# Vector-engine tail of the attention output projection: which query-block halves are added inside the pair loop and which after it

A Trainium2 kernel in raw Bass, reviewed for correctness before it was run.

## The reference

~~~python
import math
import jax, jax.numpy as jnp
from jax import lax
import numpy as np
D_MODEL = 1024
BATCH = 1
SEQ = 1024
DEPTH = 2
CHUNK = 64
N_MIXERS = 2
N_SB_LAYERS = (DEPTH + 1) // 2
N_CV_LAYERS = DEPTH // 2
SB_HEADS = 16
SB_HEAD_DIM = D_MODEL // SB_HEADS
Q_BLOCK = 128
CONV_WIDTH = 31
N_EXPERTS = 16
N_GROUPS = 4
EXPERTS_PER_GROUP = N_EXPERTS // N_GROUPS
TOP_K = 2
D_EXPERT = 512
EXPERT_BLOCK = 256
NORM_EPS = 1e-6
kernel_name = "hybrid_stickbreak_conformer_groupmoe"
def rms_norm(x, g):
    xf = x.astype(jnp.float32)
    y = xf * lax.rsqrt(jnp.mean(xf * xf, axis=-1, keepdims=True) + NORM_EPS)
    return (y * g.astype(jnp.float32)).astype(x.dtype)
def layer_norm(x, g, b):
    xf = x.astype(jnp.float32)
    mu = jnp.mean(xf, axis=-1, keepdims=True)
    var = jnp.mean(jnp.square(xf - mu), axis=-1, keepdims=True)
    y = (xf - mu) * lax.rsqrt(var + NORM_EPS) * g.astype(jnp.float32) + b.astype(jnp.float32)
    return y.astype(x.dtype)
def modulate(h, shift, scale):
    return h * (1 + scale[:, None, :]) + shift[:, None, :]
def stick_breaking_attention(q, k, v):
    S = q.shape[2]
    inv_sqrt_d = 1.0 / math.sqrt(q.shape[-1])
    outs = []
    for qb in range(S // Q_BLOCK):
        q0, q1 = qb * Q_BLOCK, (qb + 1) * Q_BLOCK
        qi = q[:, :, q0:q1]
        kj = k[:, :, :q1]
        vj = v[:, :, :q1]
        z = jnp.einsum('bhqd,bhkd->bhqk', qi, kj).astype(jnp.float32) * inv_sqrt_d
        t_idx = q0 + jnp.arange(Q_BLOCK)[:, None]
        s_idx = jnp.arange(q1)[None, :]
        mask = s_idx < t_idx
        log_beta = jax.nn.log_sigmoid(z)
        log_1m_beta = jnp.where(mask, jax.nn.log_sigmoid(-z), 0.0)
        acc = lax.cumsum(log_1m_beta, axis=3, reverse=True) - log_1m_beta
        a = jnp.where(mask, jnp.exp(log_beta + acc), 0.0)
        outs.append(jnp.einsum('bhqk,bhkd->bhqd', a.astype(v.dtype), vj))
    return jnp.concatenate(outs, axis=2)
def stick_breaking_mixer(h, w_qkv, w_o):
    B, S, D = h.shape
    qkv = (h @ w_qkv).reshape(B, S, 3, SB_HEADS, SB_HEAD_DIM)
    q = qkv[:, :, 0].transpose(0, 2, 1, 3)
    k = qkv[:, :, 1].transpose(0, 2, 1, 3)
    v = qkv[:, :, 2].transpose(0, 2, 1, 3)
    o = stick_breaking_attention(q, k, v).transpose(0, 2, 1, 3).reshape(B, S, D)
    return o @ w_o
def conformer_conv_module(h, w_in, b_in, w_dw, b_dw, ln_g, ln_b, w_out, b_out):
    D = h.shape[-1]
    u = h @ w_in + b_in
    u = u[..., :D] * jax.nn.sigmoid(u[..., D:])
    u = lax.conv_general_dilated(
        u, w_dw[:, None, :].astype(u.dtype),
        window_strides=(1,), padding=[(CONV_WIDTH - 1, 0)],
        dimension_numbers=('NWC', 'WIO', 'NWC'), feature_group_count=D) + b_dw
    u = jax.nn.silu(layer_norm(u, ln_g, ln_b))
    return u @ w_out + b_out
def route(hf, w_router, b_router):
    T = hf.shape[0]
    scores = jax.nn.sigmoid((hf @ w_router).astype(jnp.float32))
    sel = scores + b_router.astype(jnp.float32)
    sel_g = sel.reshape(T, N_GROUPS, EXPERTS_PER_GROUP)
    group_score = jnp.sum(lax.top_k(sel_g, TOP_K)[0], axis=-1)
    g = jnp.argmax(group_score, axis=-1)
    in_group = jnp.take_along_axis(sel_g, g[:, None, None], axis=1)[:, 0]
    _, local = lax.top_k(in_group, TOP_K)
    idx = g[:, None] * EXPERTS_PER_GROUP + local
    w = jnp.take_along_axis(scores, idx, axis=1)
    w = w / jnp.sum(w, axis=-1, keepdims=True)
    return idx.astype(jnp.int32), w
def moe_ffn(h, w_router, b_router, w_gate, w_up, w_down):
    B, S, D = h.shape
    T = B * S
    TK = T * TOP_K
    hf = h.reshape(T, D)
    idx, wts = route(hf, w_router, b_router)
    flat_e = idx.reshape(-1)
    flat_tok = jnp.repeat(jnp.arange(T, dtype=jnp.int32), TOP_K)
    flat_w = wts.reshape(-1)
    counts = jax.ops.segment_sum(jnp.ones((TK,), jnp.int32), flat_e, num_segments=N_EXPERTS)
    padded = (counts + EXPERT_BLOCK - 1) // EXPERT_BLOCK * EXPERT_BLOCK
    pad_end = jnp.cumsum(padded)
    pad_start = pad_end - padded
    start = jnp.cumsum(counts) - counts
    order = jnp.argsort(flat_e)
    se = flat_e[order]
    dest = pad_start[se] + (jnp.arange(TK, dtype=jnp.int32) - start[se])
    n_rows = TK + N_EXPERTS * EXPERT_BLOCK
    n_blk = n_rows // EXPERT_BLOCK
    row_tok = jnp.full((n_rows,), T, jnp.int32).at[dest].set(flat_tok[order])
    row_w = jnp.zeros((n_rows,), jnp.float32).at[dest].set(flat_w[order])
    blk_e = jnp.minimum(jnp.searchsorted(pad_end, jnp.arange(n_blk) * EXPERT_BLOCK, side='right'),
                        N_EXPERTS - 1).astype(jnp.int32)
    h_pad = jnp.concatenate([hf, jnp.zeros((1, D), hf.dtype)], axis=0)
    xb = h_pad[row_tok].reshape(n_blk, EXPERT_BLOCK, D)
    def expert_block(args):
        xe, e = args
        return (jax.nn.silu(xe @ w_gate[e]) * (xe @ w_up[e])) @ w_down[e]
    yb = lax.map(expert_block, (xb, blk_e)).reshape(n_rows, D)
    y = jnp.zeros((T + 1, D), yb.dtype).at[row_tok].add(yb * row_w[:, None].astype(yb.dtype))
    return y[:T].reshape(B, S, D)
def setup_inputs(seed: int = 0) -> dict:
    key = jax.random.key(seed)
    ks = jax.random.split(key, 24)
    D, F, E = D_MODEL, D_EXPERT, N_EXPERTS
    nrm = lambda k, shape, s: jax.random.normal(k, shape, jnp.float32) * s
    return {
        "x": nrm(ks[0], (BATCH, SEQ, D), 1.0),
        "c": nrm(ks[1], (BATCH, D), 1.0),
        "norm1_g": 1.0 + nrm(ks[2], (DEPTH, D), 0.02),
        "norm2_g": 1.0 + nrm(ks[3], (DEPTH, D), 0.02),
        "w_ada": nrm(ks[4], (DEPTH, D, 6 * D), 0.5 * D ** -0.5),
        "b_ada": nrm(ks[5], (DEPTH, 6 * D), 0.02),
        "sb_w_qkv": nrm(ks[6], (N_SB_LAYERS, D, 3 * D), D ** -0.5),
        "sb_w_o": nrm(ks[7], (N_SB_LAYERS, D, D), D ** -0.5),
        "cv_w_in": nrm(ks[8], (N_CV_LAYERS, D, 2 * D), D ** -0.5),
        "cv_b_in": nrm(ks[9], (N_CV_LAYERS, 2 * D), 0.02),
        "cv_w_dw": nrm(ks[10], (N_CV_LAYERS, CONV_WIDTH, D), CONV_WIDTH ** -0.5),
        "cv_b_dw": nrm(ks[11], (N_CV_LAYERS, D), 0.02),
        "cv_ln_g": 1.0 + nrm(ks[12], (N_CV_LAYERS, D), 0.02),
        "cv_ln_b": nrm(ks[13], (N_CV_LAYERS, D), 0.02),
        "cv_w_out": nrm(ks[14], (N_CV_LAYERS, D, D), D ** -0.5),
        "cv_b_out": nrm(ks[15], (N_CV_LAYERS, D), 0.02),
        "w_router": nrm(ks[16], (D, E), D ** -0.5),
        "b_router": nrm(ks[17], (E,), 0.01),
        "moe_w_gate": nrm(ks[18], (DEPTH, E, D, F), D ** -0.5),
        "moe_w_up": nrm(ks[19], (DEPTH, E, D, F), D ** -0.5),
        "moe_w_down": nrm(ks[20], (DEPTH, E, F, D), F ** -0.5),
        "final_g": 1.0 + nrm(ks[21], (D,), 0.02),
    }
def reference(x, c, norm1_g, norm2_g, w_ada, b_ada, sb_w_qkv, sb_w_o,
              cv_w_in, cv_b_in, cv_w_dw, cv_b_dw, cv_ln_g, cv_ln_b, cv_w_out, cv_b_out,
              w_router, b_router, moe_w_gate, moe_w_up, moe_w_down, final_g):
    cond = jax.nn.silu(c)
    for layer in range(DEPTH):
        mod = cond @ w_ada[layer] + b_ada[layer]
        sh1, sc1, g1, sh2, sc2, g2 = jnp.split(mod, 6, axis=-1)
        h = modulate(rms_norm(x, norm1_g[layer]), sh1, sc1)
        j = layer // N_MIXERS
        if layer % N_MIXERS == 0:
            y = stick_breaking_mixer(h, sb_w_qkv[j], sb_w_o[j])
        else:
            y = conformer_conv_module(h, cv_w_in[j], cv_b_in[j], cv_w_dw[j], cv_b_dw[j],
                                      cv_ln_g[j], cv_ln_b[j], cv_w_out[j], cv_b_out[j])
        x = x + g1[:, None, :] * y
        h = modulate(rms_norm(x, norm2_g[layer]), sh2, sc2)
        x = x + g2[:, None, :] * moe_ffn(h, w_router, b_router,
                                        moe_w_gate[layer], moe_w_up[layer], moe_w_down[layer])
    return rms_norm(x, final_g)
_drawn_inputs = setup_inputs
def setup_inputs(seed=0):
    import zlib
    import numpy as np
    out = dict(_drawn_inputs(seed))
    spreads = {}
    factors = {'cv_b_in': 4.233,
     'cv_b_dw': 3.283,
     'cv_ln_g': 3.633,
     'cv_ln_b': 4.353,
     'cv_b_out': 3.555,
     'final_g': 2.75}
    for name, (base, spread) in spreads.items():
        noise = np.random.default_rng([zlib.crc32(name.encode()), seed]).standard_normal(out[name].shape)
        drawn = base * np.exp(spread * noise) if base else spread * noise
        out[name] = __import__('jax').numpy.asarray(drawn.astype(out[name].dtype))
    for name, factor in factors.items():
        out[name] = (out[name] * factor).astype(out[name].dtype)
    return out
~~~

## The kernel before

This version failed with a data race:

~~~text
PsumBankConflict: PSUM bank conflict (core 0): DVE READ(ps) and the earlier PE WRITE(ps) both use PSUM bank 7, partitions 0-31, and nothing orders them: the earlier instruction is PE instruction #2048 and engine DVE is only synchronized with PE instructions through #2046. Two engines may not access one 2048-byte PSUM bank within the same 32-partition quadrant at the same time, reads included and whether or not their bytes overlap (here partitions 0-127 on PE and 0-127 on DVE): the bank is one single-ported RAM per partition and the hardware does not arbitrate. On trn2 the NEFF runs to completion and NRT reports TRAINIUM_NC_ERROR_TYPE_PSUM_COLLISION (NRT_EXEC_COMPLETED_WITH_ERR, code 1004), a colliding read can return corrupted data and a colliding Activation or DVE write is mostly dropped; measured for every pairing of a PE write, an Activation read or write and a DVE read or write in one block, clean across quadrants and across banks. Order the two with a semaphore wait, or put them on different banks. (neuron-cc's scheduler fences such pairs, in a pass concourse does not run; Tile serializes the accesses to each PSUM bank.)
Prior Instruction I-7898 :  PE Matmult out=[dt.float32@ps_set+3584:[[4096, 128], [1, 512]]] in=[dt.float32@ring_set+5632:[[12288, 128], [1, 512]], dt.float32@oT_set+384:[[1024, 128], [1, 128]]] start_tensor_calc=False stop_tensor_calc=False tile_size=(128, 128) tile_position=(0, 0) 
[cut]
~~~

Parts that the change does not touch are left out, as marked.

~~~python
from contextlib import ExitStack
import concourse.bass as bass
from concourse import mybir
P = 128
T, D, F, E = 1024, 1024, 512, 16
HEADS, HD = 16, 64
TT, DC = T // P, D // P
GROUPS, EPG = 4, 4
CW = 31
EPS = 1e-6
PIECE = DC * 512
ADA = 12
FIRST_ADA = 4
REST_ADA = 2 * ADA - FIRST_ADA
MAXBLK = 32
TABLE = MAXBLK + 2
ADD_TAPS = [10] * (DC - 2) + [9] * 2
PE_TAPS = [0] * (DC - 2) + [7] * 2
def trunk(nc, x, c_col, b_ada, final_g, vec_cols, b_out, b_router, w_router, w_ada, w_qkv, w_o, w_in, w_out,
          w_gate, w_up, w_down, out):
    f32, i32 = mybir.dt.float32, mybir.dt.int32
    ALU, ACT, AX = mybir.AluOpType, mybir.ActivationFunctionType, mybir.AxisListType
    ds = bass.ds
    mod_dram = nc.dram_tensor("mod_rows", (2 * 6 * D,), f32, kind="Internal").ap()
    h_dram = [nc.dram_tensor(f"h_rows{l}", (T, D), f32, kind="Internal").ap() for l in range(2)]
    y_dram = [nc.dram_tensor(f"expert_rows{l}", (MAXBLK * P, D), f32, kind="Internal").ap() for l in range(2)]
    ctx = ExitStack()
    with ctx:
        def sb(name, shape, dt=f32):
            return ctx.enter_context(nc.sbuf_tensor(name, shape, dt))
        def sem(name):
            return ctx.enter_context(nc.semaphore(name))
# ... lines 33 to 75 left out
        UW = T + CW - 1
# ... lines 77 to 96 left out
        ps = ctx.enter_context(nc.psum_tensor("ps", [P, 8 * 512], f32))
# ... lines 98 to 149 left out
        MOD = [(0, 0, 1, 2), (0, 3, 4, 5), (1, 0, 1, 2), (1, 3, 4, 5)]
        def qk_bank(n):
            return 0 if n % 2 else 6
        PAIRS = TT * DC
# ... lines 154 to 466 left out
                if 1 <= p <= PAIRS:
                    keep_turned(p - 1, 0)
                if p < PAIRS:
                    betas(p, 0)
                    omegas(p, 1)
                    betas(p, 1)
                if 1 <= p <= PAIRS:
                    keep_turned(p - 1, 1)
                if p >= 2 and (p - 2) % 4 == 3:
                    keep_outputs((p - 2) // 4)
                if p >= 19 and (p - 19) % DC == 0:
                    act.wait_ge(x_made, 2 * ((p - 19) // DC) + 2)
                    square(1, (p - 19) // DC)
            act.wait_ge(x_made, 2 * (TT - 1))
            square(1, TT - 2)
            roots(1, 0, TT - 1)
            def moe(l):
                keep_scores(l, 1)
                def keep(b):
                    act.wait_ge(x_turned[l], b + 1)
                    for c in range(4):
                        ins = nc.scalar.activation(xT[:, c, :], bank(2)[:, c * P:(c + 1) * P], ACT.Identity,
                                                   bias=modc[:, 2 * l + 1, 0, c:c + 1],
                                                   scale=modc[:, 2 * l + 1, 1, c:c + 1])
                    ins.then_inc(xT_kept[l], 1)
                keep(0)
                blocks = act.value_load(bounds[0:1, E:E + 1], min_val=1, max_val=MAXBLK)
                with act.Fori(0, blocks) as b:
                    act.wait_ge(gate_done[l], b + 1)
                    nc.scalar.activation(sg, bank(0), ACT.Silu).then_inc(silu_done[l], 1)
                    act.wait_ge(up_done[l], 2 * b + 2)
                    keep(b + 1)
            act.wait_ge(x_made, 2 * TT)
            square(1, TT - 1)
            roots(1, TT - 1)
            act.wait_ge(modc_made, 4)
            for t in range(TT):
                norm_keep(1, t)
                if t == TT - 2:
                    keep_scores(0, 0)
            moe(0)
            for t in range(TT + 2):
                if t < TT:
                    act.wait_ge(x_added[0], t + 1)
                    square(2, t)
                    roots(2, t)
                if t >= 2:
                    norm_keep(2, t - 2)
            for c in range(DC):
                g = 4 * ((c + 1) % 2)
                act.wait_ge(in_done, c + 1)
                nc.scalar.activation(usig[:, c % 2, :], bank(g + 2, 2), ACT.Sigmoid,
                                     bias=b_in_c[:, 8 + c:9 + c]).then_inc(usig_done, 1)
                act.wait_ge(u_done, c + 1)
                if c == 1:
                    for n in range(sum(PE_TAPS)):
                        ins = nc.scalar.activation(diag(n), ident[:, :], ACT.Copy, scale=w_dw_c[:, diag_chunk[n],
                                                   diag_tap[n]:diag_tap[n] + 1])
                    ins.then_inc(diag_made, 1)
                for j in range(ADD_TAPS[c]):
                    if j == 0:
                        if c:
                            act.wait_ge(conv_done, c)
                        dst = acc2
                    else:
                        if c or j > 2:
                            act.wait_ge(tap_added, added_before(c) + max(j - 2, 0))
                        dst = tapp[:, j % 2, :]
                    nc.scalar.activation(dst, upad[:, c % 2, j:j + T], ACT.Copy,
                                         scale=w_dw_c[:, c, j:j + 1]).then_inc(tap_made, 1)
            act.wait_ge(in_done, DC)
            for c in range(DC):
                act.wait_ge(cv_moved, c + 1)
                nc.scalar.activation(hT[:, c, :], cv[:, c, :], ACT.Square).then_inc(squared, 1)
            for half in range(2):
                std = tapp[:, 1, 512 * half:512 * half + 512]
                act.wait_ge(var_kept, half + 1)
                nc.scalar.activation(std, std, ACT.Sqrt, bias=eps[:, :], scale=1.0 / D).then_inc(ln_root, 1)
            for half in range(2):
                for c in range(DC):
                    act.wait_ge(cv_moved, DC * (half + 1) + c + 1)
                    at = slice(512 * half, 512 * half + 512)
                    nc.scalar.activation(hT[:, c, at], cv[:, c, at], ACT.Silu, bias=ln_b_c[:, c:c + 1],
                                         scale=ln_g_c[:, c:c + 1]).then_inc(ln_done, 1)
            for t in range(TT + 1):
                if t < TT:
                    act.wait_ge(out_used, 2 * t + 2)
                    square(3, t)
                    roots(3, t)
                if t >= 1:
                    norm_keep(3, t - 1)
                if t == TT - 1:
                    keep_scores(1, 0)
            moe(1)
            for t in range(TT):
                act.wait_ge(x_added[1], t + 1)
                square(4, t)
                roots(4, t)
        @block.vector
        def _(dve):
            steps = [0]
            def step(ins):
                steps[0] += 1
                ins.then_inc(dve_step, 1)
                dve.wait_ge(dve_step, steps[0])
            V = nc.vector
            for n, dst in enumerate((tokid[:, :], pref_g[:, :, :].rearrange("p t g -> p (t g)"),
                                     pref_e[:, :, :].rearrange("p t e -> p (t e)"))):
                dve.wait_ge(const_made, 3 + n)
                step(V.tensor_copy(dst, iota_i[:, 0:dst.shape[1]]))
            V.tensor_scalar(tile_first[:, :], tokid[:, :], tokid[:, 0:1], None, ALU.subtract)
            def norm_scale(n, t):
                dve.wait_ge(root_done, TT * n + t + 1)
                step(V.reciprocal(rstd[:, t:t + 1], rstd[:, t:t + 1]))
                if n == 4:
                    if t >= 2:
                        dve.wait_ge(out_stored[t % 2], 16 * (t // 2))
                    V.scalar_tensor_tensor(hbuf[t % 2], xtile(t), rstd[:, t:t + 1], bcA[:, :], ALU.mult,
                                           ALU.mult).then_inc(final_made, 1)
                    return
                if t >= 4 and n != 1:
                    dve.wait_ge(h_turned, TT * n + t - 3)
                    if n == 3:
                        dve.wait_ge(h_stored[t % 4], 16 * (TT // 4 + t // 4))
                V.tensor_scalar(hrow(n, t), xtile(t), rstd[:, t:t + 1], None, ALU.mult).then_inc(h_made, 1)
            def norm_keep(n, t):
                dve.wait_ge(h_turned, TT * n + t + 1)
                for c in range(4, DC):
                    ins = V.tensor_scalar(hT[:, c, t * P:(t + 1) * P], bank(2 * (t % 2) + 1)[:, (c - 4) * P:(c - 3) * P],
                                          modc[:, n, 1, c:c + 1], modc[:, n, 0, c:c + 1], ALU.mult, ALU.add)
                ins.then_inc(h_kept2, 1)
            def make_modc(n):
                V.scalar_tensor_tensor(modc[:, n, 1, :], modc[:, n, 1, :], 1.0, norm_c[:, DC * n:DC * (n + 1)],
                                       ALU.add, ALU.mult).then_inc(modc_made, 1)
            for t in range(4):
                norm_scale(0, t)
            dve.wait_ge(cols_loaded, 64)
            for n in range(FIRST_ADA):
                dve.wait_ge(ada_used, n + 1)
                at = kv[0:1, 512 * n:512 * n + 512]
                V.tensor_tensor(at, bank(4 + n)[0:1, :], at, ALU.add).then_inc(ada_row, 1)
            dve.wait_ge(row_turned, 1)
            V.tensor_copy(modc[:, 0, 0, :], bank(4)[:, 0:DC])
            V.scalar_tensor_tensor(modc[:, 0, 1, :], bank(4)[:, DC:2 * DC], 1.0, norm_c[:, 0:DC], ALU.add,
                                   ALU.mult).then_inc(modc_made, 1)
            dve.wait_ge(modc_made, 1)
            for t in range(TT):
                if t >= 4:
                    norm_scale(0, t)
                norm_keep(0, t)
            V.memset(oT[:, :, :], 0.0).then_inc(bias_zeroed, 1)
            dve.wait_ge(h_turned, TT)
            def sum_pieces(i, first=False):
                for u in range(2):
                    dve.wait_ge(ada_loaded[u], 16 * i + 16)
                    dve.wait_ge(bias_loaded[u], 16 * i + 16)
                    if not first:
                        dve.wait_ge(ada_reduced, 2 * i + u - 1)
                    for c in range(DC):
                        if c:
                            dve.wait_ge(ada_step, 14 * i + 7 * u + c)
                        ins = V.scalar_tensor_tensor(ada_sum[:, u, :], vslot[u][:, 512 * c:512 * c + 512],
                                                     cond[:, c:c + 1], ada_sum[:, u, :] if c else bias[:, u, :],
                                                     ALU.mult, ALU.add)
                        ins.then_inc(ada_step if c < DC - 1 else ada_summed, 1)
            sum_pieces(0, first=True)
            with dve.Fori(1, REST_ADA // 2) as i:
                sum_pieces(i)
            def probabilities(p, u):
                w, g = (p // DC + 1) * P, 2 * p + u
                dve.wait_ge(omega_done, g + 1)
                V.tensor_tensor_scan(pbuf[:, u, D - w:D][:, ::-1], omega[:, u, 0:w][:, ::-1], omega[:, u, 0:w], 1.0,
                                     ALU.mult, ALU.bypass).then_inc(scanned, 1)
                dve.wait_ge(scanned, g + 1)
                dve.wait_ge(sig_done, g + 1)
                if p:
                    dve.wait_ge(prob_turned, chunks_before(g - 1))
                V.tensor_tensor(prob[:, u, 0:w], beta[:, u, 0:w], pbuf[:, u, D - w + 1:D + 1],
                                ALU.mult).then_inc(prob_made, 1)
            def add_projection(qb, half):
                n, cs = 2 * qb + half, slice(512 * half, 512 * half + 512)
                xt = xq[:, qb, 4 * half:4 * half + 4, :].rearrange("p c j -> p (c j)")
                dve.wait_ge(wo_done, n + 1)
                dve.wait_ge(gate_loaded, 16)
                dve.wait_ge(x_again, 16 * (qb + 1))
                V.tensor_tensor(xt, wo_bank(qb, half), bcC[:, cs], ALU.mult).then_inc(wo_scaled, 1)
                dve.wait_ge(wo_scaled, n + 1)
                V.tensor_tensor(xt, xt, bcB[:, cs], ALU.add).then_inc(x_made, 1)
            dve.wait_ge(proj_done, 32)
            V.memset(ring[:, 2, 0:D], 0.0).then_inc(zeros_made, 1)
            for p in range(PAIRS):
                if p == DC:
                    dve.wait_ge(modc_loaded, 32 * 3)
                    for n in range(1, 4):
                        make_modc(n)
                probabilities(p, 0)
                probabilities(p, 1)
                for half in range(2):
                    if p >= 14 + 4 * half and (p - 14 - 4 * half) % DC == 0:
                        add_projection((p - 14 - 4 * half) // DC, half)
            add_projection(TT - 2, 0)
            add_projection(TT - 2, 1)
            for t in range(TT - 1):
                norm_scale(1, t)
            for half in range(2):
                add_projection(TT - 1, half)
            def moe(l):
                sc, sel, a, b, m0, m1, both_ = (tmp(n) for n in (0, 1, 2, 3, 4, 5, 6))
                gs, g1, g2, g3 = (tmp(n, GROUPS) for n in (7, 8, 9, 10))
                one = lambda n: tmp(n, 1)
                def wide(ap, w):
                    return ap.to_broadcast([P, TT, w])
                dve.wait_ge(score_done[l], 1)
                dve.wait_ge(cols_loaded, 64)
                score = bank(6)[:, 0:TT * E].rearrange("p (t e) -> p t e", t=TT)
                V.tensor_copy(sc, score)
                step(V.tensor_tensor(sel, score, brt[:, :].unsqueeze(1).to_broadcast([P, TT, E]), ALU.add))
                s4 = sel.rearrange("p t (g e) -> p t g e", e=EPG)
                r = [s4[:, :, :, j] for j in range(EPG)]
                V.tensor_tensor(gs, r[0], r[1], ALU.max)
                V.tensor_tensor(g1, r[0], r[1], ALU.min)
                V.tensor_tensor(g2, r[2], r[3], ALU.max)
                step(V.tensor_tensor(g3, r[2], r[3], ALU.min))
                step(V.tensor_tensor(g1, g1, g3, ALU.max))
                step(V.tensor_tensor(g3, gs, g2, ALU.min))
                step(V.tensor_tensor(gs, gs, g2, ALU.max))
                step(V.tensor_tensor(g1, g1, g3, ALU.max))
                step(V.tensor_tensor(gs, gs, g1, ALU.add))
                def first_largest(dst, src, prefer, w, scratch, top):
                    step(V.tensor_reduce(top, src, AX.X, ALU.max))
                    step(V.tensor_tensor(scratch, src, wide(top, w), ALU.is_equal))
                    step(V.tensor_tensor(scratch, scratch, prefer, ALU.mult))
                    step(V.tensor_reduce(top, scratch, AX.X, ALU.max))
                    step(V.tensor_tensor(dst, scratch, wide(top, w), ALU.is_equal))
                first_largest(g2, gs, pref_g[:, :, :], GROUPS, g1, one(11))
                step(V.tensor_scalar(g3, g2, -1.0, 1e30, ALU.add, ALU.mult))
                a4, w4 = a.rearrange("p t (g e) -> p t g e", e=EPG), [P, TT, GROUPS, EPG]
                for j in range(EPG):
                    V.tensor_tensor(a4[:, :, :, j], r[j], g2, ALU.mult)
                step(V.memset(both_, 0.0))
                for j in range(EPG):
                    ins = V.tensor_tensor(a4[:, :, :, j], a4[:, :, :, j], g3, ALU.add)
                step(ins)
                first_largest(m0, a, pref_e[:, :, :], E, b, one(11))
                step(V.tensor_scalar(b, m0, -1e30, None, ALU.mult))
                step(V.tensor_tensor(a, a, b, ALU.add))
                first_largest(m1, a, pref_e[:, :, :], E, b, one(11))
                step(V.tensor_tensor(both_, m0, m1, ALU.add))
                run = spare[:, 12 * P:12 * P + (TT + 1) * E].rearrange("p (t e) -> p t e", e=E)
                step(V.memset(run[:, 0, :], 0.0))
                for t in range(TT):
                    step(V.tensor_tensor(run[:, t + 1, :], run[:, t, :], both_[:, t, :], ALU.add))
                V.tensor_copy(b, both_).then_inc(picked[l], 1)
                dve.wait_ge(counted[l], 1)
                dest_f, slot_f = dest[:, :, :].rearrange("p k t -> p (k t)"), spare[:, 18 * P:18 * P + 4 * TT].rearrange(
                    "p (h n) -> p h n", h=2)
                cnt, nb, cum, zero = (spare[:, (14 + n) * P:(14 + n) * P + E] for n in range(4))
                step(V.memset(nb, 1.0))
                step(V.memset(zero, 0.0))
                step(V.tensor_copy(cnt, bank(5)[:, P:P + E]))
                for j in range(1, T // P):
                    step(V.scalar_tensor_tensor(nb, cnt, float(j * P), nb, ALU.is_gt, ALU.add))
                step(V.tensor_tensor_scan(cum, nb, zero, 0.0, ALU.add, ALU.add))
                V.memset(bounds[:, :], 0)
                V.tensor_tensor(nb, cum, nb, ALU.subtract).then_inc(dve_step, 1)
                steps[0] += 1
                dve.wait_ge(dve_step, steps[0])
                V.tensor_copy(bounds[:, 1:E + 1], cum[0:1, :]).then_inc(bounds_made[l], 1)
                step(V.tensor_scalar(nb, nb, float(P), None, ALU.mult))
                step(V.tensor_tensor(b, bank(5)[:, 0:P].rearrange("p (t e) -> p t e", t=TT),
                                     nb.unsqueeze(1).to_broadcast([P, TT, E]), ALU.add))
                for k, m in enumerate((m0, m1)):
                    step(V.tensor_tensor(a, b, m, ALU.mult))
                    step(V.tensor_reduce(one(11)[:, :, 0], a, AX.X, ALU.add))
                    step(V.tensor_copy(dest[:, k, :], one(11)[:, :, 0]))
                step(V.tensor_single_scalar(slot_i[:, 0, :], dest_f, P - 1, ALU.bitwise_and))
                step(V.tensor_single_scalar(slot_i[:, 1, :], dest_f, P.bit_length() - 1, ALU.arith_shift_right))
                step(V.tensor_copy(slot_f, slot_i[:, :, :]))
                V.tensor_tensor(low_hot, lane[:, :].unsqueeze(1).to_broadcast([P, 2 * TT, P]),
                                slot_f[:, 0, :].unsqueeze(2).to_broadcast([P, 2 * TT, P]), ALU.is_equal)
                step(V.tensor_tensor(high_hot, lane[:, 0:TABLE].unsqueeze(1).to_broadcast([P, 2 * TT, TABLE]),
                                     slot_f[:, 1, :].unsqueeze(2).to_broadcast([P, 2 * TT, TABLE]), ALU.is_equal))
                V.tensor_scalar(high_row, high_hot, tokid[:, 0:1], None, ALU.mult).then_inc(hot_made[l], 1)
                for k in range(2):
                    V.tensor_tensor(high_tile[:, TT * k:TT * (k + 1), :], high_hot[:, TT * k:TT * (k + 1), :],
                                    tile_first[:, :].unsqueeze(2).to_broadcast([P, TT, TABLE]),
                                    ALU.mult).then_inc(hot_made[l], 1)
                dve.wait_ge(table_summed[l], 1)
                V.tensor_copy(slot_tok[:, :], bank(6)[:, 0:TABLE]).then_inc(table_made[l], 1)
                for k, m in enumerate((m0, m1)):
                    step(V.tensor_tensor(a, sc, m, ALU.mult))
                    step(V.tensor_reduce(wts[:, k, :], a, AX.X, ALU.add))
                step(V.tensor_tensor(one(11)[:, :, 0], wts[:, 0, :], wts[:, 1, :], ALU.add))
                step(V.reciprocal(one(11)[:, :, 0], one(11)[:, :, 0]))
                for k in range(2):
                    step(V.tensor_tensor(wts[:, k, :], wts[:, k, :], one(11)[:, :, 0], ALU.mult))
                def keep(b):
                    dve.wait_ge(x_turned[l], b + 1)
                    for c in range(4, DC):
                        ins = V.tensor_scalar(xT[:, c, :], bank(3)[:, (c - 4) * P:(c - 3) * P],
                                              modc[:, 2 * l + 1, 1, c:c + 1], modc[:, 2 * l + 1, 0, c:c + 1],
                                              ALU.mult, ALU.add)
                    ins.then_inc(xT_kept2[l], 1)
                keep(0)
                dve.wait_ge(gate_loaded, 16 * (2 * l + 2))
                blocks = dve.value_load(bounds[0:1, E:E + 1], min_val=1, max_val=MAXBLK)
                with dve.Fori(0, blocks) as n:
                    dve.wait_ge(silu_done[l], n + 1)
                    for f in range(2):
                        dve.wait_ge(up_done[l], 2 * n + f + 1)
                        at = slice(256 * f, 256 * f + 256)
                        V.tensor_tensor(ha[:, at], sg[:, at], bank((1, 7)[f])[:, 0:256], ALU.mult).then_inc(
                            ha_made[l], 1)
                    for f in range(2):
                        dve.wait_ge(ha_turned[l], 2 * n + f + 1)
                        V.tensor_copy(haT[:, 256 * f:256 * f + 256], bank((4, 0)[f])[:, 0:256]).then_inc(haT_kept[l], 1)
                    keep(n + 1)
                    dve.wait_ge(stored[l], 16 * n + 16)
                    for f in range(2):
                        dve.wait_ge(down_done[l], 2 * n + f + 1)
                        V.tensor_tensor(yo[:, 512 * f:512 * f + 512], bank(5 + f), bcC[:, 512 * f:512 * f + 512],
                                        ALU.mult).then_inc(y_kept[l], 1)
            def combine(l, t):
                dve.wait_ge(y_gathered[l][t % 4], 32 * (t // 4 + 1))
                step(V.scalar_tensor_tensor(xtile(t), ygat[t % 4][:, 0, :], wts[:, 0, t:t + 1], xtile(t), ALU.mult,
                                            ALU.add))
                V.scalar_tensor_tensor(xtile(t), ygat[t % 4][:, 1, :], wts[:, 1, t:t + 1], xtile(t), ALU.mult,
                                       ALU.add).then_inc(x_added[l], 1)
            norm_keep(1, 0)
            norm_scale(1, TT - 1)
            for t in range(1, TT):
                norm_keep(1, t)
            dve.wait_ge(const_made, 6)
            V.tensor_copy(lane[:, :], iota_i[:, :])
            moe(0)
            for t in range(TT + 2):
                if t < TT:
                    combine(0, t)
                if 1 <= t <= TT:
                    norm_scale(2, t - 1)
                if t >= 2:
                    norm_keep(2, t - 2)
            step(V.memset(upad[:, :, 0:CW - 1], 0.0))
            for c in range(DC):
                g = 4 * ((c + 1) % 2)
                dve.wait_ge(usig_done, c + 1)
                u = upad[:, c % 2, :]
                V.scalar_tensor_tensor(u[:, CW - 1:UW], bank(g, 2), b_in_c[:, c:c + 1], usig[:, c % 2, :], ALU.add,
                                       ALU.mult).then_inc(u_done, 1)
                dve.wait_ge(u_done, c + 1)
                first = ADD_TAPS[c]
                step(V.tensor_scalar(cv[:, c, :], u[:, first:first + T], w_dw_c[:, c, first:first + 1],
                                     b_dw_c[:, c:c + 1], ALU.mult, ALU.add))
                for k in range(first + 1, CW - PE_TAPS[c]):
                    step(V.scalar_tensor_tensor(cv[:, c, :], u[:, k:k + T], w_dw_c[:, c, k:k + 1], cv[:, c, :],
                                                ALU.mult, ALU.add))
                if PE_TAPS[c]:
                    dve.wait_ge(taps_summed, sum(n > 0 for n in PE_TAPS[:c + 1]))
                    step(V.tensor_tensor(cv[:, c, :], cv[:, c, :], bank(taps_bank(c), 2), ALU.add))
                dve.wait_ge(tap_added, added_before(c + 1))
                V.tensor_tensor(cv[:, c, :], cv[:, c, :], acc2, ALU.add).then_inc(conv_done, 1)
            dve.wait_ge(ln_summed, 1)
            step(V.tensor_scalar(usig[:, 0, :], bank(6, 2), 1.0 / D, None, ALU.mult))
            step(V.tensor_copy(acc2, usig[:, 0, :]))
            for c in range(DC):
                V.tensor_tensor(cv[:, c, :], cv[:, c, :], acc2, ALU.subtract).then_inc(cv_moved, 1)
            for half in range(2):
                dve.wait_ge(ln_summed, half + 2)
                V.tensor_copy(tapp[:, 1, 512 * half:512 * half + 512], bank(2 + half)).then_inc(var_kept, 1)
            for half in range(2):
                at = slice(512 * half, 512 * half + 512)
                dve.wait_ge(ln_root, half + 1)
                step(V.reciprocal(tapp[:, 1, at], tapp[:, 1, at]))
                for c in range(DC):
                    V.tensor_tensor(cv[:, c, at], cv[:, c, at], tapp[:, 1, at], ALU.mult).then_inc(cv_moved, 1)
            dve.wait_ge(bc_loaded, 16)
            dve.wait_ge(gate_loaded, 16 * 3)
            for t in range(TT):
                for half in range(2):
                    n = 2 * t + half
                    cs = slice(512 * half, 512 * half + 512)
                    dve.wait_ge(out_done, n + 1)
                    y = acc2[:, cs]
                    step(V.tensor_tensor(y, bank(6 + n % 2), tapp[:, 0, cs], ALU.add))
                    step(V.tensor_tensor(y, y, bcC[:, cs], ALU.mult))
                    xt = xq[:, t, 4 * half:4 * half + 4, :].rearrange("p c j -> p (c j)")
                    V.tensor_tensor(xt, xt, y, ALU.add).then_inc(out_used, 1)
                norm_scale(3, t)
                if t:
                    norm_keep(3, t - 1)
            norm_keep(3, TT - 1)
            moe(1)
            dve.wait_ge(bc_loaded, 32)
            for t in range(TT + 1):
                if t < TT:
                    combine(1, t)
                if t:
                    norm_scale(4, t - 1)
        @block.tensor
        def _(pe):
            mm = nc.tensor.matmul
# ... lines 868 to 1152 left out
def kernel(**inputs):
# ... lines 1154 to 1188 left out
    for name, v in data.items():
        v = np.ascontiguousarray(v)
        arrays[f"in_{name}"] = v
        args.append(nc.dram_tensor(f"in_{name}", v.shape, mybir.dt.from_np(v.dtype), kind="ExternalInput").ap())
    out = nc.dram_tensor("out_x", (T, D), mybir.dt.float32, kind="ExternalOutput").ap()
# ... lines 1194 to 1197 left out
~~~

## The change

The attention output projection is folded into the residual one 512-column half at a time. Most halves are handled inside the Vector engine's loop over head pairs, and the last few after it. The edit makes the code after the loop handle only the halves that the loop has not already taken. Each of the 16 (query block, half) pieces is then scaled, added and counted exactly once, in PE order.

~~~diff
--- before.py
+++ after.py
@@ -663,9 +663,8 @@
                 probabilities(p, 1)
                 for half in range(2):
                     if p >= 14 + 4 * half and (p - 14 - 4 * half) % DC == 0:
                         add_projection((p - 14 - 4 * half) // DC, half)
-            add_projection(TT - 2, 0)
             add_projection(TT - 2, 1)
             for t in range(TT - 1):
                 norm_scale(1, t)
             for half in range(2):
~~~

## The check

The check is the build for the chip, then a run in the instruction-level simulator with its race detector on. The run must end, and the outputs must be finite and agree with the reference within bounds. The ways it can end:

A. it passes
B. a data race: two accesses to the same memory (SBUF, PSUM or DRAM) that nothing orders, a PSUM bank conflict among them
C. a semaphore race: a wait that different increments can meet, or an increment or clear that is not ordered with a wait and can change what the wait sees
D. deadlock or hang: instructions wait on each other for ever, whether the build finds the cycle, the simulator stops, or the run times out
E. NaN or inf turns up in an output or on the way
F. wrong values: finite, but they differ from the reference by more than the check allows
G. a read of memory that was never written or still holds another tile's data, or an access out of bounds
H. the build refuses the kernel: no space, an operand or instruction that the hardware rules do not allow, or a check of the builder such as low-precision accumulation
I. the chip stops the program with an error

## The review, before the run

**Which calls the loop makes.** `PAIRS = TT * DC` is 64, so `p` runs from 0 to 63.
- For half 0, `p >= 14` and `(p - 14) % 8 == 0` gives p = 14, 22, 30, 38, 46, 54, 62, which is qb 0 to 6.
- For half 1, p = 18, 26, 34, 42, 50, 58 gives qb 0 to 5. The next would be p = 66, outside the loop.

The loop therefore already performs (6,0), and only (6,1) is left for qb 6. The removed line ran (TT-2, 0) = (6,0) a second time. After the change the order is n = 0 to 12 in the loop, 13 after it, then 14 and 15 from `for half in range(2): add_projection(TT - 1, half)`. Each piece occurs once, in order.

**Does this explain the reported conflict?** The PE write is to `ps+3584`, bank 7. It reads `ring+5632`, which is 4096 + 3·512, so piece 1, chunk 3. It also reads `oT+384`, chunk 3. That is a half-1 projection still accumulating (`stop_tensor_calc=False`).

The repeated (6,0) call waited on `wo_done >= 13`, long satisfied. The real (6,0) had already raised `wo_scaled` to 13, so PE was free to start (6,1). If both halves of qb 6 share bank 7, the second read meets exactly this write. A rough PE count (about 500 before attention, 1344 for the pairs, 16 per projected block) puts #2048 near the end of attention. The same in-loop pattern had run cleanly for earlier blocks. The Trainium skill's PSUM page says two engines may not touch one bank and quadrant at once, reads included, so a stale wait is enough to fail.

**`wo_scaled`.** Each call increments once, and `dve.wait_ge(wo_scaled, n + 1)` now meets exactly the n+1-th increment. With the repeat, the count ran one ahead from n = 13, and that wait no longer ordered the in-place `xt` read after its write. This is now closed.

**`x_made`.** There are 16 increments in total.
- ACT in the loop waits for 2t+2 at p = 19+8t, t = 0 to 5. DVE supplies that at p = 18+8t.
- ACT then waits for `2 * (TT - 1)` = 14 before `square(1, TT - 2)`. DVE reaches 14 only after (6,1), so the whole row tile 6 is written.
- `2 * TT` = 16 is reached after (7,1).

No wait needed the extra increment, so removing it starves nobody.

**Deadlock in the tail.** DVE runs (6,1), then `norm_scale(1, 0..6)`, then (7,0) and (7,1).
- `norm_scale` needs `roots(1, 0, TT - 1)` from ACT. ACT reaches it after its last output copy and `x_made >= 14`.
- The last probabilities that PE and ACT need are already issued by DVE.
- (7,·) needs `wo_done` 15 and 16. If PE reuses bank 7 for qb 7, it needs `wo_scaled >= 14`, which (6,1) supplies before DVE waits on roots.
- ACT's wait for 16 follows `roots(1, 0, 7)`, so there is no cycle.

**`x_again` and `bcB`.** The threshold `16 * (qb + 1)` is per block. If the residual reload into `bcB` is gated by `x_made`, the count now matches blocks completed. The early count, which could have let the qb 7 reload overtake (6,1), is gone.

**xq overwrite.** Block 6 is written from p = 62, after its scores (p = 48 to 55).

**Numerics, shapes, uninitialised reads.** No operand, dtype or address changes. The repeat recomputed the same half from PSUM, so its loss removes no contribution.

**Least trusted place.** The PE side of the tail is not shown: the remaining chunks of wo(6,1), `wo_bank(7, half)`, and the waits before wo(7,0). The failed run stopped before them, so a schedule slip there would show as another bank conflict or a hang. The visible counts give no sign of one.

A 0.81, B 0.08, C 0.02, D 0.04, E 0.01, F 0.02, G 0.01, H 0.005, I 0.005.

Forecast: A

## The result

The version passed the check. It also gave the right result on a Trainium2 chip.

## Why

**Each half is now added once.** `PAIRS = TT * DC` is 64, so the loop runs p = 0 to 63. The guard `if p >= 14 + 4 * half and (p - 14 - 4 * half) % DC == 0:` is met for half 0 at p = 14, 22, 30, 38, 46, 54 and 62, which is blocks 0 to 6. For half 1 it is met at p = 18 to 58 in steps of 8, which is blocks 0 to 5. The code after the loop adds (6,1), (7,0) and (7,1), so n = 2·qb + half runs 0 to 15 without a repeat or a gap.

**What the earlier run decides.** With `add_projection(TT - 2, 0)` still in place, (6,0) ran twice. The second call waited on `dve.wait_ge(wo_done, n + 1)` with n = 12. That count of 13 had already been met at p = 62, so the wait ordered nothing new.

After the first call's read had raised `wo_scaled` to 13, nothing on DVE's side kept PE from writing the bank again. The report shows a PE write to bank 7 in the middle of an accumulation (`start_tensor_calc=False stop_tensor_calc=False`) and a DVE read of the same bank. The PSUM page of the Trainium skill counts any such overlap in one bank and quadrant as a collision, reads included. The failed and the passing version differ only in that one call. The body of `wo_bank` is left out, so it is inferred from the report that the repeated read and the next half share bank 7.

**The counters fit again.** `wo_scaled` rises once per call, and `dve.wait_ge(wo_scaled, n + 1)` now asks for exactly that call's own increment. With the repeat it stood at 14 before (6,1) was scaled, so the in-place add of (6,1) no longer waited for its own multiply. Any PE wait on 14 would also have been released early.

`x_made` now ends at 16 instead of 17. ACT waits for `2 * (TT - 1)`, which is 14, before `square(1, TT - 2)`. That count is reached exactly when (6,1) has been added. It waits for `2 * TT`, which is 16, before `square(1, TT - 1)`, and (7,1) supplies it.

**The tail does not close a cycle.** On ACT, the wait for 14 and `roots(1, 0, TT - 1)` come before the wait for 16. On DVE, (6,1) comes first, then `norm_scale(1, t)` for t = 0 to 6, then block 7. DVE thus supplies 14 before it waits for the roots, and ACT gives the roots before it needs block 7.

**No value is lost.** A call first overwrites `xt` with bank times gate and then adds `bcB`. Run twice on unchanged inputs it gives the same result, so the repeat contributed nothing.

**Small slips that would break it (not run).**
- If (6,1) were removed as well, `x_made` would stop at 13. ACT's wait for 14 stands before its roots, and DVE's wait in `norm_scale` stands before block 7. ACT would wait for DVE and DVE for ACT.
- If the loop offset were 16 instead of 14, half 0 would fire at p = 16 to 56, blocks 0 to 5 only, and (6,0) would be left to the tail. Half 1 would move to p = 20 as well. ACT's wait for `x_made` 2 at the end of its p = 19 would then stand before `betas(20, 0)`, which DVE's `probabilities(20, 0)` appears to need before it can reach (0,1), so the two engines would probably stop inside the loop already.

**Not settled.** PE's own waits before it reuses the projection banks, and the reload of `bcB`, are in lines left out. The pass shows that they agree with these counts, not how. No run isolates the early `wo_scaled` or `x_made` count as a fault of its own.

## On a chip

A simulator pass leaves open the real timing between engines. The run on a Trainium2 chip gave the right result for the inputs it used. For the ordering the detector's pass says more, because the detector reports two accesses that nothing orders, while the chip run shows only the timing that it had.

## The review in hindsight

The review was right. The deciding step was listing the trips of the loop guard: "p = 14, 22, 30, 38, 46, 54, 62, which is qb 0 to 6". That shows (6,0) was already done and that the deleted line was a repeat. The review then tied the repeat to the report through a wait that was "long satisfied", and checked that `x_made` still reaches 14 and 16.

One step is weak: "A rough PE count (about 500 before attention, 1344 for the pairs, 16 per projected block)" rests on PE code that is left out, so it could not confirm where #2048 falls. The forecast does not need it. The bank address, the `oT` offset and the two accumulation flags were the evidence that could be read directly.

## What to carry to other kernels

When the last trips of a software-pipelined loop are peeled off behind it, list the trips that the loop guard really takes and check that loop and tail together cover every piece exactly once. A repeated consumer can be harmless in its values and still race: its wait is on a count already met, so the producer may be refilling the bank. After removing or adding such a call, recount every semaphore that it raises against all waits on it, since an extra increment can release later waits early and a missing one can stop both engines.
